# A change to a kernel

A Trainium2 kernel in Tile. Each change is traced through the code before it is run; then its result is given, and at the end why.

## The inputs

From the reference program:

~~~python
D_MODEL = 1024
BATCH = 1
SEQ = 1024
DEPTH = 1
DEC_BATCH = 8
DEC_SEQ = 4
PAST_LEN = 4096
PAGE_SIZE = 128
N_HEADS_A = 8
N_KV_A = 2
HD_A = 64
GROUP_A = N_HEADS_A // N_KV_A
WINDOW = 128
BLOCK = WINDOW
ROPE_THETA = 500000.0
ROPE_DIM = HD_A // 4
N_HEADS_R = 4
DK_R = 128
DV_R = 256
RET_CHUNK = 128
RET_THETA = 10000.0
D_FF = 3 * D_MODEL
CONV_W = 3
EPS = 1e-6
NEG_INF = -1e30
Q_A = N_HEADS_A * HD_A
KV_A = N_KV_A * HD_A
QK_R = N_HEADS_R * DK_R
V_R = N_HEADS_R * DV_R
D_IN = Q_A + 2 * KV_A + 2 * QK_R + 2 * V_R + 2 * D_MODEL
kernel_name = 'hybrid_swa_sink_retention_convffn_step'
_drawn_inputs = setup_inputs
def setup_inputs(seed: int = 0) -> dict:
    key = jax.random.key(seed)
    ks = jax.random.split(key, 20)
    F2 = 2 * D_FF
    def nrm(k, shape, scale):
        return jax.random.normal(k, shape, jnp.float32) * scale
    return {
        'x_prompt': nrm(ks[0], (BATCH, SEQ, D_MODEL), 1.0),
        'x_sample': nrm(ks[1], (DEC_BATCH, DEC_SEQ, D_MODEL), 1.0),
        'cache_k': nrm(ks[2], (DEPTH, DEC_BATCH, WINDOW, N_KV_A, HD_A), 1.0),
        'cache_v': nrm(ks[3], (DEPTH, DEC_BATCH, WINDOW, N_KV_A, HD_A), 1.0),
        'state_ret': nrm(ks[4], (DEPTH, DEC_BATCH, N_HEADS_R, DK_R, DV_R), 0.3),
        'state_conv': nrm(ks[5], (DEPTH, DEC_BATCH, CONV_W - 1, F2), 1.0),
        'w_in': nrm(ks[6], (DEPTH, D_MODEL, D_IN), D_MODEL ** -0.5),
        'attn_sinks': nrm(ks[7], (DEPTH, N_HEADS_A), 0.5),
        'w_a_proj': nrm(ks[8], (DEPTH, Q_A, D_MODEL), Q_A ** -0.5),
        'w_r_proj': nrm(ks[9], (DEPTH, V_R, D_MODEL), V_R ** -0.5),
        'w_o': nrm(ks[10], (DEPTH, D_MODEL, D_MODEL), D_MODEL ** -0.5),
        'g_pre_mix': 1.0 + nrm(ks[11], (DEPTH, D_MODEL), 0.05),
        'g_post_mix': 1.0 + nrm(ks[12], (DEPTH, D_MODEL), 0.05),
        'g_pre_ffn': 1.0 + nrm(ks[13], (DEPTH, D_MODEL), 0.05),
        'g_post_ffn': 1.0 + nrm(ks[14], (DEPTH, D_MODEL), 0.05),
        'w_up': nrm(ks[15], (DEPTH, D_MODEL, F2), D_MODEL ** -0.5),
        'conv_w': nrm(ks[16], (DEPTH, CONV_W, F2), CONV_W ** -0.5),
        'conv_b': nrm(ks[17], (DEPTH, F2), 0.01),
        'w_down': nrm(ks[18], (DEPTH, D_FF, D_MODEL), D_FF ** -0.5),
    }
def setup_inputs(seed=0):
    import zlib
    import numpy as np
    out = dict(_drawn_inputs(seed))
    spreads = {}
    factors = {'attn_sinks': 22.64, 'conv_b': 6.899}
    for name, (base, spread) in spreads.items():
        noise = np.random.default_rng([zlib.crc32(name.encode()), seed]).standard_normal(out[name].shape)
        drawn = base * np.exp(spread * noise) if base else spread * noise
        out[name] = __import__('jax').numpy.asarray(drawn.astype(out[name].dtype))
    for name, factor in factors.items():
        out[name] = (out[name] * factor).astype(out[name].dtype)
    return out
~~~

## The kernel

This version passes the check below. Parts that the changes do not touch are left out, as marked.

~~~python
import itertools
import numpy as np
from contextlib import ExitStack
import concourse.bass as bass
import concourse.tile as tile
from concourse import mybir
from concourse.masks import make_identity
F32 = mybir.dt.float32
F32R = mybir.dt.float32r
U32 = mybir.dt.uint32
AF = mybir.ActivationFunctionType
ALU = mybir.AluOpType
AX = mybir.AxisListType
PSUM = bass.MemoryType.PSUM
DRAM = bass.MemoryType.DRAM
P = 128
D = 1024
KD = D // P
SEQ = 1024
NB = 8
DB, DS = 8, 4
NS = DB * DS
T = NS + SEQ
SMP = 8
CHUNKS = [(0, 288), (288, 384), (672, 384)]
CTILES = [(8, 0, 1), (2, 3, 4), (5, 6, 7)]
LCHUNKS = [(0, 416), (416, 384), (800, 256)]
LTILES = [(8, 0, 1, 2), (3, 4, 5), (6, 7)]
PAST = 4096
DFF = 3072
F2 = 2 * DFF
NPAIR = DFF // P
SLICE = 4
EPS = 1e-6
NEG = -1e30
Q0, K0, V0, QR0, KR0, VR0, GR0, GA0, GM0 = (
    0, 512, 640, 768, 1280, 1792, 2816, 3840, 4864)
GAMMA = [1.0 - 2.0 ** (-5 - h) for h in range(4)]
DK_SCALE = 128.0 ** -0.5
def rows(tt):
    return NS if tt == SMP else P
def cols(tt):
    return slice(0, NS) if tt == SMP else slice(NS + P * tt, NS + P * tt + P)
def constants():
    f = np.float32
    pos = np.concatenate([np.tile(PAST + np.arange(DS), DB), np.arange(SEQ)]).astype(f)
# ... lines 47 to 55 left out
    rcos, rsin = np.cos(th).astype(f), np.sin(th).astype(f)
# ... lines 57 to 88 left out
A_SHUF = [i + 8 if i < 8 else (i - 8 if i < 16 else i) for i in range(32)]
R_SHUF = [i ^ 1 for i in range(32)]
NPRE = 3
N_T = 16
NGR = 3
NG1 = 3
NLAST = 2
A11, A12, A22, S1, S2, S3, S4 = range(7)
PORD = (A11, A12, S2, S3, A22, S1, S4)
HW = T // 4
ROWS_A22 = [(0, NS), (NS, P), (NS + P, HW - NS - P), (2 * HW + 8, P), (2 * HW + 8 + P, P)]
ROWS_S4 = [(HW, P), (HW + P, P), (2 * HW - 8, 16)]
LASTP = [(0, 136, [(3 * HW, 8), (3 * HW + 8, P)]), (136, 128, [(3 * HW + 136, P)])]
NU = 6 * DB
UW = NU + 2 + SEQ
def trunk(ctx, tc, I, O):
    nc = tc.nc
    mult, add, sub = ALU.mult, ALU.add, ALU.subtract
    V, S, G, TE = nc.vector, nc.scalar, nc.gpsimd, nc.tensor
    ld, st = nc.sync, nc.gpsimd
    def pool(name, bufs=1, stack=None, side="right", **kw):
        if stack is not None:
            kw.update(side=side, reuse_waits="tile")
        return (stack or ctx).enter_context(tc.tile_pool(name=name, bufs=bufs, **kw))
    w_in, w_up, w_down = I["w_in"][0], I["w_up"][0], I["w_down"][0]
# ... lines 114 to 116 left out
    gm_d = dram.tile([2 * KD, P, T], F32, name="gm_d")
    a_d = dram.tile([KD, P, T], F32, name="a_d")
    z_d = dram.tile([4, P, 7, 2, HW], F32, name="z_d")
    r_d = dram.tile([4, 1, P, KD, 2 * P], F32, name="r_d")
    new_d = dram.tile([2, NS, P], F32, name="new_d")
    x2_d = dram.tile([NB + 1, P, D], F32, name="x2_d")
    h_d = dram.tile([NPAIR, P, T], F32, name="h_d")
    t_d = dram.tile([NPAIR // 2, P, 4, 2, HW], F32, name="t_d")
    s_d = dram.tile([4, 3, P, KD, 2 * P], F32, name="s_d")
    cst = pool("cst")
    sml = pool("sml", 4)
    wraw = pool("wraw", 2)
    wsp = pool("wsp", 3)
    x_stack, t_stack, ps_stack, tr_stack, at_stack = (ExitStack() for _ in range(5))
    xpool = pool("xpool", stack=x_stack, side="left")
    tpool = pool("tpool", N_T, stack=t_stack, side="left")
    def ppool(name, bufs, stack):
        return pool(name, bufs, stack=stack, side="left", space=PSUM)
    pmm = ppool("pmm", 2, ps_stack)
    pa = ppool("pa", 3, ps_stack)
    pb = ppool("pb", 2, ps_stack)
    pc1 = ppool("pc1", 1, ps_stack)
    def TT(name, shape=(P, T), dt=F32):
        return tpool.tile(list(shape), dt, name=name, tag="T")
    gt_stack, rt_stack, ph_stack = ExitStack(), ExitStack(), ExitStack()
    gpool = pool("gpool", 2, stack=gt_stack)
    rpool = pool("rpool", 3, stack=rt_stack)
    def RT(name):
        return rpool.tile([P, 384], F32, name=name, tag="rope")
    def GT(name):
        return gpool.tile([P, 384], F32, name=name, tag="stage")
    def pin(ins):
        tc.keep_in_program_order(ins)
    PIN = [False]
    def pinned(ins):
        if PIN[0]:
            pin(ins)
    def psum(pl, tag, dt=F32):
        return pl.tile([P, 512], dt, name="ps_" + tag, tag=tag)
    def ps_mm():
        return psum(pmm, "mm")
    def ps_a(dt=F32):
        return psum(pa, "a", dt)
    def ps_b(dt=F32):
        return psum(pb, "b", dt)
    def ps_c(dt=F32):
        return psum(pc1, "c", dt)
    def ps_8(j=0):
        return psum(p8, "mt"[j])
    def ps_t():
        return ps_8(1)
    ident = cst.tile([P, P], F32, name="ident")
    make_identity(nc, ident)
    mhalf = cst.tile([P, 16], F32, name="mhalf")
    G.memset(mhalf, -0.5)
    X = (xpool.tile([P, KD, T], F32R, name="xh"), xpool.tile([P, KD, T], F32R, name="xl"))
    def f32(ap):
        return ap.bitcast(F32)
    def ew(eng, out, in0, in1, op):
        if eng is V:
            pinned(V.scalar_tensor_tensor(out=out, in0=in0, scalar=1.0, in1=in1, op0=mult, op1=op))
        else:
            eng.tensor_tensor(out=out, in0=in0, in1=in1, op=op)
    def split(hi, lo, src, eng=None):
        pinned(S.copy(out=hi, in_=src))
        ew(eng or V, lo, src, f32(hi), sub)
    def weights(k, n, parts, where=None, eng=None, later=None):
        raw = wraw.tile([P, k, n], F32, name="w_raw", tag="raw")
        for dst, src in parts:
            ld.dma_start(out=dst(raw), in_=src)
        if where is not None:
            tag = {"tag": "T"} if where is tpool else {"bufs": 2}
            hi = where.tile([P, k, n], F32R, name="w_hiT", **tag)
            lo = where.tile([P, k, n], F32R, name="w_loT", **tag)
        else:
            hi = wsp.tile([P, k, n], F32R, name="w_hi", tag="hi")
            lo = wsp.tile([P, k, n], F32R, name="w_lo", tag="lo")
# ... lines 194 to 199 left out
        return hi, lo
    def wcols(w, c0, n, r0=0, k=KD, **kw):
        src = w[r0:r0 + k * P, c0:c0 + n].rearrange("(k p) n -> p k n", p=P)
        return weights(k, n, [(lambda r: r, src)], **kw)
    def mm3(ps, wh, wl, xh, xl, start, stop, **kw):
        TE.matmul(ps, wh, xh, start=start, stop=False, **kw)
        TE.matmul(ps, wh, xl, start=False, stop=False, **kw)
        TE.matmul(ps, wl, xh, start=False, stop=stop, **kw)
    def sample_cols(t):
        for i in range(2):
            G.tensor_copy(out=t[:, :, NS * i:NS * i + NS], in_=X[i][:, :, 0:NS])
    def halves_of(t):
        return t.rearrange("p (j x c) -> p j x c", j=2, x=2)
    def actX(k, c0, n):
        return X[0][:, k, c0:c0 + n], X[1][:, k, c0:c0 + n]
    def gemm_chunk(w, act, c0, n, nk=KD, n0=0, ps=None):
        wh, wl = w
        ps = ps_mm() if ps is None else ps
        for k in range(nk):
            xh, xl = act(k, c0, n)
            mm3(ps[:, :n], wh[:, k, n0:n0 + P], wl[:, k, n0:n0 + P], xh, xl, k == 0, k == nk - 1)
        return ps[:, :n]
    def gemm(w, act, evac, nk=KD, n0=0):
        for ci, (c0, n) in enumerate(CHUNKS):
            evac(ci, c0, n, gemm_chunk(w, act, c0, n, nk, n0))
    def rsqrt_mean(ss, n, r, c):
        ms = sml.tile([P, 16], F32, name="ms")
        pinned(V.tensor_scalar(out=ms[:r, :c], in0=ss, scalar1=1.0 / n, scalar2=EPS, op0=mult, op1=add))
        rs = sml.tile([P, 16], F32, name="rs")
        G.tensor_tensor(out=rs[:r, :c], in0=ms[:r, :c], in1=mhalf[:r, :c], op=ALU.pow)
        return rs[:r, :c]
    def quad_sums(w, d, m, pt, kk, q):
        q = q[:, :, :2 * P]
        for u in range(2):
            r0, c0 = 1024 * pt + 512 * kk, (m + 4 * u) * P
            pin(ld.dma_start(out=q[:, :, u * P:u * P + P],
                             in_=w[r0:r0 + 512, c0:c0 + P].rearrange("(k p) n -> p k n", p=P)))
        a11, a12, a21, a22 = (q[:, r::2, u * P:u * P + P] for u in range(2) for r in range(2))
        ew(V, a22, a21, a22, add)
        ew(V, a21, a11, a21, sub)
        ew(V, a11, a22, a11, sub)
        ew(V, a12, a12, a11, sub)
        st.dma_start(out=d[m, pt, :, 4 * kk:4 * kk + 4], in_=q)
    def down_sums(n, q):
        quad_sums(w_down, s_d, n // 6, n // 2 % 3, n % 2, q)
    def quad_weights(raw, w, d, p, c, pt):
# ... lines 246 to 254 left out
        hi = wsp.tile([P, KD, P], F32R, name="w_hi", tag="hi")
        lo = wsp.tile([P, KD, P], F32R, name="w_lo", tag="lo")
        split(hi, lo, raw)
        return hi, lo
    def load_x(dst, tt):
        return ld.dma_start(out=dst, in_=xs_in if tt == SMP else xp[tt * P:(tt + 1) * P, :])
    def to_X(src, tt, psf, qs=None):
        n, c = rows(tt), cols(tt)
        per = min(KD, 512 // n)
        for q in range(KD // per) if qs is None else qs:
            ps = psf()
            for k in range(per):
                TE.transpose(ps[:, k * n:(k + 1) * n],
                             src[:, (per * q + k) * P:(per * q + k + 1) * P], ident[:n, :n])
            v = ps[:, :per * n].rearrange("p (k t) -> p k t", k=per)
            split(X[0][:, per * q:per * q + per, c], X[1][:, per * q:per * q + per, c], v)
    def bcast(vec, name):
        t = TT(name, (P, D))
        ld.dma_start(out=t, in_=vec.partition_broadcast(P))
        return t
    def rope(ps, c0, n, mask, cosT, sinT, out):
        sh = RT("sh")
        V.stream_shuffle(sh[:, :n], ps, mask)
        t1 = RT("t1") if out is None else out
        V.tensor_tensor(out=t1[:, :n], in0=ps, in1=cosT[:, c0:c0 + n], op=mult)
        V.tensor_tensor(out=sh[:, :n], in0=sh[:, :n], in1=sinT[:, c0:c0 + n], op=mult)
        V.tensor_tensor(out=t1[:, :n], in0=t1[:, :n], in1=sh[:, :n], op=add)
        return t1[:, :n]
    def norm_load(tt):
        xt = (TT("xt", (P, D)) if tt in (SMP, 0, 1) else p0.tile([P, D], F32, name="xt", bufs=2))[:rows(tt)]
        pin(load_x(xt, tt))
        return xt
    def norm_square(xt):
        n = xt.shape[0]
        xn = p0.tile([P, D], F32, name="xn", bufs=3)[:n]
        ss = sml.tile([P, 1], F32, name="ss")[:n]
        pinned(S.activation(xn, xt, AF.Square, accum_out=ss))
        return xn, ss
    def norm_scale(xn, xt, r, g, n=slice(0, D)):
        pinned(V.scalar_tensor_tensor(out=xn[:, n], in0=xt[:, n], scalar=r, in1=g, op0=mult, op1=mult))
    def norm_in(tt, xt=None):
        n = rows(tt)
        xt = norm_load(tt) if xt is None else xt
        xn, ss = norm_square(xt)
        norm_scale(xn, xt, rsqrt_mean(ss, D, n, 1), g_pre[:n])
        PIN[0] = False
        to_X(xn, tt, ps_a)
    attp = pool("attp", 1, stack=at_stack)
    p0 = pool("p0", 1, stack=ph_stack)
    g_row = p0.tile([1, D], F32, name="g_row")
    one = p0.tile([1, P], F32, name="one")
    V.memset(one, 1.0)
    x8 = norm_load(SMP)
    pin(ld.dma_start(out=g_row, in_=I["g_pre_mix"][0].partition_broadcast(1)))
    x0, x1 = norm_load(0), norm_load(1)
    g_pre = p0.tile([P, D], F32, name="g_pre")
# ... lines 311 to 314 left out
    kv8 = attp.tile([P, 2, 2, P], F32, name="kv8")
    kT8 = attp.tile([P, NS], F32, name="kT8")
    qs8 = attp.tile([P, 2, 4, NS], F32, name="qs8")
    G.memset(qs8, 0.0)
    halves = (slice(0, 64), slice(64, 128))
    def ev_k(ci, c0, n, ps):
        t = rope(ps, c0, n, A_SHUF, acos, asin, None)
        for v in range(2):
# ... lines 323 to 327 left out
        if ci != 1:
# ... lines 329 to 333 left out
            S.copy(out=kv8[:, 0, 1 - ci // 2, :], in_=ps2[:, :P])
    def ev_v(ci, c0, n, ps):
        t = RT("vT")[:, :n]
        S.copy(out=t, in_=ps)
# ... lines 338 to 352 left out
    def q_weights(j, **kw):
        def src(c0):
            return w_in[:, c0:c0 + 64].rearrange("(k p) n -> p k n", p=P)
        return weights(KD, P, [(lambda r: r[:, :, 0:64], src(64 * j)),
                               (lambda r: r[:, :, 64:128], src(256 + 64 * j))], **kw)
    def ev_q(j):
        def ev(ci, c0, n, ps):
            t = rope(ps, c0, n, A_SHUF, acos, asin, None)
            for v in range(2):
                a, b = halves[v], halves[1 - v]
                q = qS[j][v]
                S.activation(q[a, c0:c0 + n], t[a], AF.Copy, scale=0.125)
                V.scalar_tensor_tensor(out=q[b, c0:c0 + n], in0=t[a], scalar=0.125,
                                       in1=f32(q[a, c0:c0 + n]), op0=mult, op1=sub)
                if ci == 0:
                    S.activation(qs8[a, v, j, :], t[a, 0:NS], AF.Copy, scale=0.125)
        return ev
    def ev_gm(m):
        def ev(ci, c0, n, ps):
            t = GT("gstage")[:, :n]
            S.copy(out=t, in_=ps)
            st.dma_start(out=gm_d[m, :, c0:c0 + n], in_=t)
        return ev
    kS = [[TT("kS%d%d" % (s, v), dt=F32R) for v in range(2)] for s in range(2)]
    vS = [TT("vS%d" % v, (P, NB, P), F32R) for v in range(2)]
    qS = [[TT("qS%d%d" % (j, v), dt=F32R) for v in range(2)] for j in range(2)]
# ... lines 379 to 384 left out
    for t, nm in ((acos, "acos"), (asin, "asin")):
        for b in (0, 64):
            ld.dma_start(out=t[b:b + 16], in_=I[nm])
    PIN[0] = True
    hs = (slice(0, 512), slice(512, D))
    def gain(hf):
        pin(S.copy(out=g_pre[:, hs[hf]], in_=gps[hf]))
    xn8, ss8 = norm_square(x8)
    r8 = rsqrt_mean(ss8, D, NS, 1)
# ... lines 394 to 412 left out
    for tt in CTILES[1]:
        norm_in(tt)
    units.append((q_weights(0, eng=G), ev_q(0)))
    units.append((q_weights(1, where=tpool, eng=G), ev_q(1)))
    for ci, (c0, n) in enumerate(CHUNKS):
        for tt in CTILES[2] if ci == 1 else ():
            norm_in(tt)
        for w, ev in units:
            ev(ci, c0, n, gemm_chunk(w, actX, c0, n))
    ph_stack.close()
    ap = pool("ap", 1, stack=ph_stack)
    def AT(name, shape, dt=F32, **kw):
        return ap.tile(list(shape), dt, name=name, **kw)
    up = AT("up", (P, 2, P), U32)
    tri = AT("tri", (P, 1, P))
    dS = [AT("dS%d" % v, (P, NB - 1, P), F32R) for v in range(2)]
    dv = AT("dv", (P, NB - 1, P), tag="ph", bufs=2)
    V.tensor_tensor(out=dv, in0=vraw[:, 1:], in1=vraw[:, :NB - 1], op=sub)
    for v in range(2):
        a, b = halves[v], halves[1 - v]
        split(dS[v][:, :, a], dS[v][:, :, b], dv[:, :, a])
    negt = AT("negt", (P, 1, 1))
    ld.dma_start(out=up, in_=I["up"])
    ld.dma_start(out=tri, in_=I["tri"])
    G.memset(negt, NEG)
    sink = AT("sink", (P, 8))
    sinkc = AT("sinkc", (P, 2))
    sinks = I["attn_sinks"][0]
    ld.dma_start(out=sink, in_=sinks.partition_broadcast(P))
    for g in range(4):
        G.tensor_copy(out=sinkc[32 * g:32 * g + 32, :], in_=sink[32 * g:32 * g + 32, g::4])
    for s, nm in enumerate("kv"):
        st.dma_start(out=O[nm + "_prompt"][0, 0].rearrange("r k d -> r (k d)"), in_=kv8[:, s, 0, :])
        dst = O[nm + "_sample"][0].rearrange("b r k d -> b r (k d)")
        st.dma_start(out=new_d[s], in_=kv8[:NS, s, 1, :])
        st.dma_start(out=dst[:, P - DS:P, :], in_=new_d[s].rearrange("(b t) c -> b t c", t=DS))
    def attn_pair(jp, blk):
        c = cols(blk)
        comb = AT("comb", (P, 4, P + 1), bufs=2)
        G.tensor_copy(out=comb[:, :, P:].rearrange("p (v j) o -> p v (j o)", v=2),
                      in_=sink.rearrange("p (v a j) -> p a v j", v=2, a=2)[:, jp])
        for v in range(2):
            ps = ps_a().rearrange("p (j s) -> p j s", j=2)
            kc = slice(c.start - P, c.stop) if blk else slice(c.start, c.stop + P)
            for jj in range(2):
                q = qS[2 * jp + jj][v][:, c]
                for s in range(2):
                    TE.matmul(ps[:, jj, :], q, kS[s][v][:, kc], start=s == 0, stop=s == 1)
            cj = comb[:, 2 * v:2 * v + 2, :P]
            cur = ps[:, :, P:] if blk else ps[:, :, :P]
            S.copy(out=cj, in_=cur)
            V.copy_predicated(out=cj, mask=up, data=ps[:, :, :P] if blk else negt.broadcast_to([P, 2, P]))
        negm = sml.tile([P, 4], F32, name="negm")
        V.tensor_reduce(out=negm, in_=comb, axis=AX.X, op=ALU.max, negate=True)
        den = sml.tile([P, 4], F32, name="den")
        for h in range(4):
            S.activation(comb[:, h, :], comb[:, h, :], AF.Exp, bias=negm[:, h:h + 1],
                         accum_out=den[:, h:h + 1])
        V.reciprocal(out=den, in_=den)
        for h in range(4):
            S.mul(comb[:, h, :P], comb[:, h, :P], den[:, h:h + 1])
        pt = ps_b()
        for h in range(4):
            TE.transpose(pt[:, h * P:(h + 1) * P], comb[:, h, :P], ident)
        ph = AT("ph", (P, 2, 4, P), F32R, bufs=2)
        split(ph[:, 0], ph[:, 1], pt.rearrange("p (h q) -> p h q", h=4))
        if blk:
            pc = AT("pc", (P, 2, 4, P), F32R, bufs=2)
            for s in range(2):
                V.tensor_tensor(out=pc[:, s], in0=f32(ph[:, s]), in1=tri.broadcast_to([P, 4, P]), op=mult)
        po = ps_c().rearrange("p (v g q) -> p v g q", v=2, g=2)
        tmp = AT("pvt", (P, 2, P))
        for v in range(2):
            ops = [(vS[v][:, blk - 1, :], ph), (dS[v][:, blk - 1, :], pc)] if blk else [(vS[v][:, 0, :], ph)]
            for i, (w, pr) in enumerate(ops):
                for s in range(2):
                    TE.matmul(po[:, v], w, pr[:, s, 2 * v:2 * v + 2, :],
                              start=i == 0 and s == 0, stop=i == len(ops) - 1 and s == 1)
            a, b = halves[v], halves[1 - v]
            S.copy(out=tmp[a], in_=po[b, v])
            V.tensor_tensor(out=tmp[a], in0=po[a, v], in1=tmp[a], op=add)
        for jj in range(2):
            split(qS[2 * jp + jj][0][:, c], qS[2 * jp + jj][1][:, c], tmp[:, jj])
    for j in range(2, 4):
        qS.append([TT("qS%d%d" % (j, v), dt=F32R) for v in range(2)])
    for blk in range(NB):
        attn_pair(0, blk)
    for m in range(NG1):
        gemm(wcols(w_in, GA0 + m * P, P), actX, ev_gm(m))
    for j in (2, 3):
        gemm(q_weights(j), actX, ev_q(j))
    for blk in range(NB):
        attn_pair(1, blk)
    for m in range(NG1, 4):
        gemm(wcols(w_in, GA0 + m * P, P), actX, ev_gm(m))
    smask, cvt, ckT = TT("smask"), TT("cvt", (P, DB, P)), TT("ckT", (P, DB * P))
    ld.dma_start(out=smask, in_=I["smask"])
    ld.dma_start(out=cvt, in_=I["cache_v"][0].rearrange("b r k d -> r b (k d)"))
    ld.dma_start(out=ckT, in_=I["ckT"])
    o8 = AT("o8", (P, P), tag="o8")
    pT9 = AT("pT9", (P, P), tag="pvt")
    G.memset(pT9, 0.0)
    for v in range(2):
        sc = TT("sc", (P, T + 1))
        lq = qs8[:, v].rearrange("p g t -> p (g t)")
        for c0, n, rhs in ((0, 512, ckT[:, 0:512]), (512, 512, ckT[:, 512:]), (SEQ, NS, kT8)):
            ps = ps_a()
            TE.matmul(ps[:, :n], lq, rhs, start=True, stop=True)
            V.tensor_tensor(out=sc[:, c0:c0 + n], in0=ps[:, :n], in1=smask[:, c0:c0 + n], op=add)
        G.tensor_copy(out=sc[:, T:], in_=sinkc[:, v:v + 1])
        negm = sml.tile([P, 1], F32, name="negm8")
        V.tensor_reduce(out=negm, in_=sc, axis=AX.X, op=ALU.max, negate=True)
        den = sml.tile([P, 4], F32, name="den")[:, :1]
        S.activation(sc, sc, AF.Exp, bias=negm, accum_out=den)
        V.reciprocal(out=den, in_=den)
        V.tensor_scalar(out=sc, in0=sc, scalar1=den, scalar2=None, op0=mult)
        pT = AT("pT", (P, DB, P), tag="pc", bufs=2)
        for q in range(2):
            ps = ps_b()
            for i in range(4):
                TE.transpose(ps[:, i * P:(i + 1) * P], sc[:, (4 * q + i) * P:(4 * q + i + 1) * P], ident)
            S.copy(out=pT[:, 4 * q:4 * q + 4, :], in_=ps.rearrange("p (b q) -> p b q", q=P))
        ps = ps_b()
        TE.transpose(ps[:NS, :P], sc[:, SEQ:T], ident)
        S.copy(out=pT9[:NS, :], in_=ps[:NS, :P])
        a = halves[v]
        po = ps_c()
        for b in range(DB):
            TE.matmul(po[a, :P], cvt[:, b, a], pT[:, b, :], start=b == 0, stop=False)
        TE.matmul(po[a, :P], kv8[:, 1, 1, a], pT9, start=False, stop=True)
        S.copy(out=o8[a], in_=po[a, :P])
    for j in range(4):
        split(qS[j][0][:, 0:NS], qS[j][1][:, 0:NS], o8[:, NS * j:NS * j + NS])
    ph_stack.close()
    wap = pool("wap", 1, stack=ph_stack)
    ta = {p: [wap.tile([P, 2, 2, HW], F32R, name="ta%d%d" % (p, i)) for i in range(2)]
          for p in (S2, S3, A22)}
    def head_sums(kk):
        a, b = ([[f32(halves_of(qS[u][i]))[:, :, x] for x in range(2)] for i in range(2)]
                for u in (kk, kk + 2))
        t1, t3, t2, t4 = (t.rearrange("p (q j c) -> p q j c", q=2, j=2)[:, q]
                          for t in (TT("ts"), TT("ts")) for q in range(2))
        for t, (h1, h0), (l1, l0) in ((t1, (a[0][1], a[0][0]), (a[1][1], a[1][0])),
                                      (t3, (b[0][1], a[0][1]), (b[1][1], a[1][1]))):
            ew(V, t, h1, h0, sub)
            ew(V, t4, l1, l0, sub)
            ew(V, t, t, t4, add)
        split(*(halves_of(q)[:, :, 1] for q in qS[kk]), t1)
        ew(V, t2, b[0][1], t1, sub)
        ew(V, t2, t2, b[1][1], add)
        ew(V, t4, b[0][0], t2, sub)
        ew(V, t4, t4, b[1][0], add)
        for p, t in ((S2, t2), (S3, t3), (A22, t4)):
            split(ta[p][0][:, kk], ta[p][1][:, kk], t)
    for kk in range(2):
        head_sums(kk)
    for m in range(4, KD + NGR):
        gemm(wcols(w_in, GA0 + m * P, P), actX, ev_gm(m))
    def a_op(p, j, kk):
        if p in ta:
            return [t[:, kk, j] for t in ta[p]]
        r, half = {A11: (0, 0), A12: (1, 0), S1: (0, 1), S4: (1, 1)}[p]
        return [halves_of(t)[:, j, half] for t in qS[2 * r + kk]]
    def a_load(m):
        raw = wraw.tile([P, 4, 2, P], F32, name="w_raw", tag="raw")
        for u in range(2):
            for d in range(2):
                c0 = (m + 4 * u) * P
                src = w_a[256 * d:256 * d + 256, c0:c0 + P].rearrange("(g d) n -> d g n", d=64)
                ld.dma_start(out=raw[64 * d:64 * d + 64, :, u], in_=src)
        return raw
    def a_weights(raw):
        (a11, a12), (a21, a22) = ([raw[:, 2 * k:2 * k + 2, u] for k in range(2)] for u in range(2))
        s1, s2 = (wap.tile([P, 2, P], F32, name="s%d" % q) for q in range(2))
        n, two = 0, None
        def sp(src):
            nonlocal n, two
            if n % 2 == 0:
                nm = ("hi", "lo")[n // 2 % 2]
                two = wsp.tile([P, 2, 2, 2, P], F32R, name="w_" + nm, tag=nm)
            t = two[:, n % 2]
            n += 1
            split(t[:, 0], t[:, 1], src)
            return t
        yield sp(a11)
        ew(V, s1, a21, a22, add)
        ew(V, s2, s1, a11, sub)
        yield sp(s2)
        yield sp(a12)
        ew(V, a21, a11, a21, sub)
        yield sp(a21)
        yield sp(a22)
        yield sp(s1)
        ew(V, a12, a12, s2, sub)
        yield sp(a12)
    def a_pair(m):
        ws = a_weights(a_load(m))
        gts, cs = [], []
        for u in range(2):
            gt = TT("gm")
            ld.dma_start(out=gt, in_=gm_d[m + 4 * u])
            S.activation(gt, gt, AF.Sigmoid)
            gts.append(gt)
        cs = [TT("ca") for _ in range(2)]
        bk = {}
        for p in (A11, S2, A12, S3, A22, S1, S4):
            t = next(ws)
            for j in range(2):
                b, first = {A11: (0, True), A12: (0, False), S2: (1, True), S3: (1, False),
                            A22: (2, True), S1: (3, True), S4: (3, False)}[p]
                if first:
                    bk[b, j] = (ps_mm, ps_b, ps_a, ps_a)[b]()[:, :HW]
                ps = bk[b, j]
                for kk in range(2):
                    xh, xl = a_op(p, j, kk)
                    mm3(ps, t[:, 0, kk], t[:, 1, kk], xh, xl, first and kk == 0, kk == 1,
                        skip_group_check=not first)
                c11, c12, c21, c22 = (halves_of(c)[:, j, x] for c in cs for x in range(2))
                if p == A11:
                    S.copy(out=c22, in_=ps)
                elif p == S2:
                    V.tensor_tensor(out=c12, in0=ps, in1=c22, op=add)
                elif p == A12:
                    S.copy(out=c11, in_=ps)
                elif p == S3:
                    V.tensor_tensor(out=c22, in0=ps, in1=c22, op=add)
                elif p == A22:
                    V.tensor_tensor(out=c21, in0=ps, in1=c22, op=add)
                elif p == S1:
                    V.tensor_tensor(out=c22, in0=ps, in1=c22, op=add)
                else:
                    V.tensor_tensor(out=c12, in0=ps, in1=c12, op=add)
            if p in (S1, S4):
                u = int(p == S1)
                ew(V, cs[u], cs[u], gts[u], mult)
                st.dma_start(out=a_d[m + 4 * u], in_=cs[u])
    for m in range(4):
        a_pair(m)
    rcos, rsin = TT("rcos"), TT("rsin")
    ld.dma_start(out=rcos, in_=I["rcos"])
    ld.dma_start(out=rsin, in_=I["rsin"])
    def ret_qk(h):
        out = []
        for nm, base in (("qr", QR0), ("kr", KR0)):
            t = TT(nm)
            def ev(ci, c0, n, ps):
                rope(ps, c0, n, R_SHUF, rcos, rsin, t[:, c0:c0 + n])
            gemm(wcols(w_in, base + P * h, P), actX, ev)
            out.append(t)
        return out
    for nm in "kv":
        pin(st.dma_start(out=O[nm + "_sample"][0].rearrange("b r k d -> b r (k d)")[:, 0:P - DS, :],
                         in_=I["cache_" + nm][0].rearrange("b r k d -> b r (k d)")[:, DS:P, :]))
    ph_stack.close()
    at_stack.close()
    rp = pool("rp", 1, stack=ph_stack)
    def ST(name, shape, dt=F32, **kw):
        return rp.tile(list(shape), dt, name=name, **kw)
    osc = ST("osc", (P, 2, 4))
    kdec = ST("kdec", (P, 2, 4))
    bm = ST("bm", (P, DB))
    for nm, t in (("osc", osc), ("kdec", kdec), ("bm", bm)):
        ld.dma_start(out=t, in_=I[nm])
    xs8 = ST("xs8", (P, KD, 2 * NS), F32R)
    sample_cols(xs8)
    def rep(a):
        return a.rearrange("p (o t) -> p o t", o=1).broadcast_to([P, 4, NS])
    def z_sums(h, z, j):
        (b11, b12), (b21, b22) = ([halves_of(t)[:, j, x] for x in range(2)] for t in z)
        t1, t2, t3, t4 = (q[:, i] for q in (ST("zt", (P, 4, HW)),) for i in range(4))
        ew(V, t1, b12, b11, sub)
        ew(V, t3, b22, b12, sub)
        ew(V, t2, b22, t1, sub)
        ew(V, t4, b21, t2, sub)
        for i, t in enumerate((t1, t2, t3, t4)):
            st.dma_start(out=z_d[h, :, 3 + i, j], in_=t)
    for h in range(4):
        gL, gS = float(GAMMA[h] ** 128), float(GAMMA[h] ** 4)
        dm = ST("dm", (P, 2, P))
        ld.dma_start(out=dm, in_=I["dmask"][:, h])
        qr, kr = ret_qk(h)
        r8 = ST("r8", (P, 2, P))
        for i, t in enumerate((qr, kr)):
            S.copy(out=r8[:, i, :].rearrange("p (o t) -> p o t", o=4), in_=rep(t[:, 0:NS]))
        gt = [TT("gate%d" % e) for e in range(2)]
        for e in range(2):
            def ev(ci, c0, n, ps):
                S.activation(gt[e][:, c0:c0 + n], ps, AF.Silu)
            gemm(wcols(w_in, GR0 + 256 * h + P * e, P), actX, ev)
        vr = [[TT("vr", (P, 4, 256), F32R) for _ in range(2)] for _ in range(2)]
        v8 = ST("v8", (P, 256), F32R)
        wv = [wcols(w_in, VR0 + 256 * h, 256, 512 * i, 4) for i in range(2)]
        for tt in [SMP] + list(range(NB)):
            ps = ps_mm()[:, :256]
# ... lines 707 to 715 left out
            if tt == SMP:
                vs = ST("vs8", (P, 256), tag="o", bufs=3)[:NS]
                S.copy(out=vs, in_=ps[32:64])
                V.tensor_tensor(out=vs, in0=ps[0:32], in1=vs, op=add)
# ... lines 720 to 723 left out
            else:
                split(vr[0][tt // 4][:, tt % 4], vr[1][tt // 4][:, tt % 4], ps)
        def finish(o, tt):
            s, n, c = int(tt == SMP), rows(tt), cols(tt)
            g = osc[:n, s, h:h + 1]
            ssq = sml.tile([P, 1], F32, name="ss")[:n]
            junk = ST("junk_r", (P, 256), mybir.dt.bfloat16)[:n]
            S.activation(junk, o, AF.Square, scale=g, accum_out=ssq)
            r = rsqrt_mean(ssq, 256, n, 1)
            V.tensor_scalar(out=r, in0=r, scalar1=g, scalar2=None, op0=mult)
            V.tensor_scalar(out=o, in0=o, scalar1=r, scalar2=None, op0=mult)
            ps = ps_c()
            for e in range(2):
                TE.transpose(ps[:, e * P:e * P + n], o[:, e * P:(e + 1) * P], ident[:n, :n])
            for e in range(2):
                V.tensor_tensor(out=gt[e][:, c], in0=ps[:, e * P:e * P + n], in1=gt[e][:, c], op=mult)
        ps = ps_a()
        TE.matmul(ps[:, :P], r8[:, 1, :], r8[:, 0, :], start=True, stop=True)
        TE.transpose(ps[:, P:2 * P], r8[:, 1, :], ident)
        t8 = ST("t8", (P, 2, P), tag="o", bufs=3)
        V.tensor_tensor(out=t8[:, 0], in0=ps[:, :P], in1=dm[:, 1], op=mult)
        S.mul(t8[:, 1], ps[:, P:2 * P], kdec[:, 1, h:h + 1])
        h8 = ST("h8", (P, 3, P), F32R)
        S.copy(out=h8[:, 0:2], in_=t8)
        V.tensor_tensor(out=h8[64:, 0:2], in0=t8[64:], in1=f32(h8)[64:, 0:2], op=sub)
        S.copy(out=h8[:, 2], in_=r8[:, 0])
        V.tensor_tensor(out=h8[:, 2, NS:2 * NS], in0=r8[:, 0, NS:2 * NS], in1=f32(h8)[:, 2, NS:2 * NS],
                        op=sub)
# ... lines 752 to 780 left out
        V.tensor_tensor(out=os8[0:32], in0=os8[0:32], in1=t9[0:32], op=add)
# ... lines 782 to 828 left out
        st.dma_start(out=z_d[h, :, 2], in_=ho[:, :, 1])
    ZP = [(r, j, half) for j in range(2) for half in range(2) for r in range(2)]
    ZN = [0, 1, 2, 3, 4, 5, 6, 7, 0, 1, 2, 3, 6, 7]
    def z_place(n):
        r, j, half = ZP[ZN[n]]
        c = (2 * j + half) * HW
        return [x[:, 4 * r:4 * r + 4, c:c + HW] for x in X]
    def load_z(n, raw):
        if n >= 2 * len(PORD):
            return
        p, j = PORD[n // 2], n % 2
        op = {A11: 0, A12: 1, S4: 2, S1: 3, S2: 4, S3: 5, A22: 6}[p]
        nk = 3 if p in (A11, A12) else 4
        st.dma_start(out=raw[:, :nk], in_=z_d[:nk, :, op, j].rearrange("k p c -> p k c"))
        split(*(x[:, :nk] for x in z_place(n)), raw[:, :nk])
        if nk == 3:
            split(*(x[:, 3] for x in z_place(n)), halves_of(gt[op])[:, j, 0])
# ... lines 846 to 848 left out
    for ci, (c0, n) in enumerate(CHUNKS):
# ... lines 850 to 862 left out
    def load_zt(n):
        load_z(n, tr.tile([P, 4, HW], F32, name="t%d" % (n % 3)))
    for n in range(4, 8):
        load_zt(n)
    def merge(m, half):
        ga = [gpool.tile([P, 2, HW], F32, name=q) for q in ("g_in", "a_in")]
        for t, d in zip(ga, (gm_d[KD + m], a_d[m])):
            ld.dma_start(out=t, in_=halves_of(d)[:, :, half])
        S.activation(ga[0], ga[0], AF.Sigmoid)
        v = halves_of(Gr[m])[:, :, half]
        V.tensor_tensor(out=v, in0=v, in1=ga[0], op=mult)
        V.tensor_tensor(out=v, in0=v, in1=ga[1], op=add)
# ... lines 875 to 891 left out
    def merged_to_X(half):
        for j in range(2):
            c = (2 * j + half) * HW
            for k in range(KD):
                split(X[0][:, k, c:c + HW], X[1][:, k, c:c + HW], Gr[k][:, c:c + HW])
    wo, zb = [], {}
    for pi, p in enumerate(PORD):
        first = p not in (A12, S3, S4)
        for c in range(2):
            hi, lo = quad_weights(wraw.tile([P, KD, P], F32, name="w_raw", tag="raw"), w_r, r_d, p, c, 0)
# ... lines 902 to 925 left out
    def quad(j, r, half, a, b):
        c = (2 * j + half) * HW
        return [f32(x)[:, 4 * r:4 * r + 4, c + a:c + b] for x in X]
    def combos(j, a, b):
        b11, b12, b21, b22 = (quad(j, r, half, a, b) for r in range(2) for half in range(2))
        if j not in raws:
            raws[j] = [tr.tile([P, 4, HW], F32, name="t%d" % q) for q in range(3)]
        t2, t3, t = [x[:, :, a:b] for x in raws[j]]
        ew(V, t3, b22[0], b12[0], sub)
        ew(V, t, b22[1], b12[1], sub)
        ew(V, t3, t3, t, add)
        ew(V, t2, t3, b11[0], add)
        ew(V, t2, t2, b11[1], add)
        ew(V, t, b21[0], t2, sub)
        ew(V, t, t, b21[1], add)
    for tt in [0, 4, SMP, 1, 2, 3, 5, 6, 7]:
# ... lines 942 to 947 left out
        s2 = sml.tile([P, 2], F32, name="s2")[:r_]
# ... lines 949 to 965 left out
        V.tensor_tensor(out=s2[:, 0:1], in0=s2[:, 0:1], in1=s2[:, 1:2], op=add)
# ... lines 967 to 971 left out
        V.tensor_tensor(out=xt, in0=xt, in1=o, op=add)
        st.dma_start(out=x2_d[tt, :r_], in_=xt)
        s1 = sml.tile([P, 1], F32, name="ss")[:r_]
        S.activation(o, xt, AF.Square, accum_out=s1)
        r = rsqrt_mean(s1, D, r_, 1)
        V.scalar_tensor_tensor(out=o, in0=xt, scalar=r, in1=g_ffn[:r_], op0=mult, op1=mult)
# ... lines 978 to 987 left out
    u3p.tile([P, 208], F32, name="below_u", bufs=1)
    fup = pool("fup", 2, stack=f_stack, side="left")
    ex = {(p, j): epool.tile([P, 2, 4, HW], F32R, name="ex%d%d" % (p, j), tag="ex")
          for p, j in ((S2, 0), (S3, 0), (A22, 0), (S2, 1), (S3, 1), (A22, 1))}
    NSPL = [0]
    def w_split(src, eng):
        NSPL[0] += 1
        if NSPL[0] % 7 == 0:
            t = wsum.tile([P, 8, P], F32R, name="w7x")
        else:
            t = wsp.tile([P, 8, P], F32R, name="w7", tag=("hi", "lo")[NSPL[0] % 7 % 2])
        S.copy(out=t[:, 0:4], in_=src)
        ew(eng, t[:, 4:8], src, f32(t)[:, 0:4], sub)
        return t
    def up_weights(i):
        r = []
        for e, m in enumerate((i, NPAIR + i)):
            q = (2 * i + e) % 3
            raw = (u3p if q == 2 else wraw).tile([P, KD, P], F32, name="w_raw", tag="raw")
            ld.dma_start(out=raw, in_=w_up[:, m * P:m * P + P].rearrange("(k p) n -> p k n", p=P))
            r.append(raw)
        return r[0][:, 0:4], r[0][:, 4:8], r[1][:, 0:4], r[1][:, 4:8]
    def up_split(ws):
        a11, a12, a21, a22 = ws
        s1, s2 = [wsum.tile([P, 4, P], F32, name="s%d" % q) for q in range(2)]
# ... lines 1013 to 1023 left out
    def extra(j, a, b):
        t2, t3, t = [x[:, :, a:b] for x in raws[j]]
        for p, src in ((S2, t2), (S3, t3), (A22, t)):
            split(ex[p, j][:, 0, :, a:b], ex[p, j][:, 1, :, a:b], src)
    def t1(j, out, eng):
        t2, b22 = raws[j][0], quad(j, 1, 1, 0, HW)
        ew(eng, out, b22[0], t2, sub)
        ew(eng, out, out, b22[1], add)
    def to_b12(j, src):
        c = (2 * j + 1) * HW
        split(X[0][:, 0:4, c:c + HW], X[1][:, 0:4, c:c + HW], src)
    fconst = fcp.tile([P, 1056], F32, name="fconst")
# ... lines 1036 to 1038 left out
    ld.dma_start(out=fconst[:, :192], in_=I["cwT"])
    ld.dma_start(out=fconst[:, 192:960], in_=I["ctxT"])
    def xop(p, j, k):
        if (p, j) in ex:
            return ex[p, j][:, 0, k], ex[p, j][:, 1, k]
        r, half = {A11: (0, 0), A12: (1, 0), S1: (0, 1), S4: (1, 1)}[p]
        c = (2 * j + half) * HW
        return X[0][:, 4 * r + k, c:c + HW], X[1][:, 4 * r + k, c:c + HW]
    def smp(a):
        return a.rearrange("p (b t) -> p b t", t=DS)
    def u_dst(u, g, j, half):
        a = (2 * j + half) * HW
        return u[:, g, NU + 2 + max(a - NS, 0):NU + 2 + a + HW - NS]
    def u_tile(i):
        u = fup.tile([P, 2, UW], F32, name="u_ext")
        us = u[:, :, :NU].rearrange("p g (b x) -> p g b x", x=6)
        G.memset(u[:, :, NU:NU + 2], 0.0)
        for g in range(2):
            G.tensor_copy(out=us[:, g, :, 0:2], in_=csn[:, g, i, :].rearrange("p (b w) -> p b w", w=2))
        return u, us
    def evict(u, us, g, j, half, ps):
        if j == half == 0:
            S.copy(out=us[:, g, :, 2:6], in_=smp(ps[:, :NS]))
            ps = ps[:, NS:]
        S.copy(out=u_dst(u, g, j, half), in_=ps)
    ahead = {}
    def prepare(i):
        ws = up_split(up_weights(i))
        u, us = u_tile(i)
        ahead[i] = itertools.chain([next(ws) for _ in range(NPRE)], ws), u, us
# ... lines 1069 to 1102 left out
    XS = []
# ... lines 1104 to 1108 left out
    NH = 6 * len(PORD)
    def load_h(n):
# ... lines 1111 to 1120 left out
        raw = tr.tile([P, 4, HW], F32, name="t%d" % (n % 3))[:, :nk]
        st.dma_start(out=raw, in_=src[:nk].rearrange("k p c -> p k c"))
# ... lines 1123 to 1126 left out
    def conv(i, u, us):
# ... lines 1128 to 1130 left out
        cs = []
        for g in range(2):
            c = fp.tile([P, T], F32, name="c_out", bufs=3)
# ... lines 1134 to 1151 left out
        st.dma_start(out=h_d[i], in_=cs[1])
        g = hprev.pop()
        t23, t41 = (tr.tile([P, 4, HW], F32, name="t%d" % q) for q in range(2))
# ... lines 1155 to 1161 left out
    def eight(i):
        u, us = u_tile(i)
        for g in range(2):
            w = wcols(w_up, (g * NPAIR + i) * P, P)
            for j in range(2):
                for half in range(2):
                    ps = gemm_chunk(w, actX, (2 * j + half) * HW, HW, ps=ps_8(j))
                    evict(u, us, g, j, half, ps)
        return u, us
    plain = [eight(0)]
    extra(0, 0, HW)
    tmp = fp.tile([P, T], F32, name="c_out", bufs=3).rearrange("p (k x) -> p k x", k=4)
# ... lines 1174 to 1181 left out
    LOADS = {A11: (0, 1), S1: (2, 3), A12: (4, 5), S4: (6, 7)}
# ... lines 1183 to 1185 left out
    for i in range(len(plain), NPAIR):
# ... lines 1187 to 1192 left out
        if i < NPAIR - 2:
            down_sums(i - 2, tr.tile([P, 4, HW], F32, name="t2"))
        done = u
    def down_weights(p, c, pt):
        raw = (wraw if p == A11 and c == 0 else fd).tile([P, KD, P], F32, name="w_raw", tag="raw", bufs=2 if p == A11 and c == 0 else 4)
        return quad_weights(raw, w_down, s_d, p, c, pt)
    wfirst = [down_weights(A11, 0, pt) for pt in range(3)]
    conv(NPAIR - 1, *done)
    st.dma_start(out=O["conv_sT"], in_=fconst[:, 192:960])
    st.dma_start(out=O["conv_pT"], in_=fconst[:, 960:1056])
# ... lines 1203 to 1207 left out
    acc = {m: fd.tile([P, T], F32, name="acc%d" % m) for m in (4, 5, 6, 7, 0, 1, 2, 3)}
    def load_x2(r0, n):
        x2 = fd.tile([P, D], F32, name="x2", bufs=3)[:n]
        src = x2_d[SMP, :NS] if r0 == 0 else x2_d.rearrange("t p d -> (t p) d")[r0 - NS:r0 - NS + n]
        ld.dma_start(out=x2, in_=src)
        return x2
    def final(r0, n, x2, end=False):
        dst = ys if r0 == 0 else O["y_prompt"][0, r0 - NS:r0 - NS + n]
        y = fp.tile([P, D], F32, name="y", tag="c_out", bufs=3)[:n]
        s2 = sml.tile([P, 2], F32, name="s2")[:n]
# ... lines 1218 to 1225 left out
        V.tensor_tensor(out=s2[:, 0:1], in0=s2[:, 0:1], in1=s2[:, 1:2], op=add)
# ... lines 1227 to 1237 left out
    def norm(n, end=False):
        for _ in range(n):
            i = rdone[0]
            rdone[0] += 1
            final(*rws[i], x2s[i], end)
            if i + 3 < len(rws):
                x2s.append(load_x2(*rws[i + 3]))
    def C(m, u, j, half):
        c = (2 * j + half) * HW
        return acc[m + 4 * u][:, c:c + HW]
# ... lines 1248 to 1263 left out
        hi, lo = down_weights(p, c, pt) if w is None else w
# ... lines 1265 to 1278 left out
    for pi, p in enumerate(PORD[:-1]):
        if p == A22:
            g_pf = fd.tile([P, D], F32, name="g_pf")
# ... lines 1282 to 1307 left out
        V.tensor_tensor(out=c12, in0=banks[1, 1, 1], in1=c12, op=add)
# ... lines 1309 to 1314 left out
_INS = ["x_prompt", "x_sample", "cache_k", "cache_v", "state_ret", "state_conv", "w_in",
        "attn_sinks", "w_a_proj", "w_r_proj", "w_o", "g_pre_mix", "g_post_mix", "g_pre_ffn",
        "g_post_ffn", "w_up", "conv_w", "conv_b", "w_down"]
_OUTS = [("y_prompt", (1, 1024, 1024)), ("y_sample", (8, 4, 1024)),
# ... lines 1319 to 1322 left out
def build(arrays):
    import concourse.bacc as bacc
    nc = bacc.Bacc("TRN2", target_bir_lowering=False, num_devices=1)
    ins = {k: nc.dram_tensor("in_" + k, a.shape, mybir.dt.from_np(a.dtype),
                             kind="ExternalInput").ap() for k, a in arrays.items()}
    outs = {k: nc.dram_tensor("out_" + k, s, F32, kind="ExternalOutput").ap() for k, s in _OUTS}
    with tile.TileContext(nc, schedule_with_timeline_sim=True) as tc:
        with ExitStack() as ctx:
            trunk(ctx, tc, ins, outs)
    return nc
def lay_in(inputs):
    a = {k: np.ascontiguousarray(inputs[k]) for k in _INS}
    w = np.concatenate([a.pop("conv_w")[0], a.pop("conv_b")])
    a["cwT"] = np.ascontiguousarray(w.reshape(4, 2, NPAIR, P).transpose(3, 1, 0, 2).reshape(P, 192))
    c = a.pop("state_conv")[0].reshape(2 * DB, 2, NPAIR, P)
    a["ctxT"] = np.ascontiguousarray(c.transpose(3, 1, 2, 0).reshape(P, 768))
    a["ckT"] = np.ascontiguousarray(a["cache_k"][0].transpose(2, 3, 0, 1).reshape(P, DB * P))
    a.update(constants())
    return a
def lay_out(got):
    got["conv_prompt"] = got["conv_pT"].reshape(P, 2, F2 // P).transpose(1, 2, 0).reshape(1, 1, 2, F2)
    got["conv_sample"] = (got["conv_sT"].reshape(P, F2 // P, 2 * DB).transpose(2, 1, 0)
                          .reshape(1, DB, 2, F2))
    return tuple(np.ascontiguousarray(got[k]) for k in
                 ("y_prompt", "y_sample", "k_prompt", "v_prompt", "ret_prompt", "conv_prompt",
                  "k_sample", "v_sample", "ret_sample", "conv_sample"))
def kernel(**inputs):
    from concourse.bass_utils import run_bass_kernel_spmd
    arrays = lay_in(inputs)
    nc = build(arrays)
    r = run_bass_kernel_spmd(nc, [{"in_" + k: a for k, a in arrays.items()}], core_ids=[0])
    return lay_out({k: r.results[0]["out_" + k] for k, _ in _OUTS})
~~~

## The check

Each version is built for the chip and then run in the instruction-level simulator with its race detector on. The run must end, and the outputs must be finite and agree with the reference within bounds. A version can fail by a data race, a semaphore race, a deadlock, NaN or inf, wrong values, a read of memory that it has not written, or a refusal by the build. The simulator fills memory that was never written with NaN and refuses most reads of bytes that still belong to an earlier tile. Tile gives a tile its slot at its first write; tiles of one tag take their slots in the order in which the code first writes them, while other ready work may be reordered; a deadlock over slots is found when the kernel is built.

## Change 1, to the kernel above

~~~diff
--- before.py
+++ after.py
@@ -436,7 +436,7 @@
     ld.dma_start(out=tri, in_=I["tri"])
     G.memset(negt, NEG)
     sink = AT("sink", (P, 8))
-    sinkc = AT("sinkc", (P, 2))
+    sinkc = attp.tile([P, 2], F32, name="sinkc")
     sinks = I["attn_sinks"][0]
     ld.dma_start(out=sink, in_=sinks.partition_broadcast(P))
     for g in range(4):
@@ -505,6 +505,31 @@
         attn_pair(1, blk)
     for m in range(NG1, 4):
         gemm(wcols(w_in, GA0 + m * P, P), actX, ev_gm(m))
+    ta = {}
+    def head_sums(kk, j):
+        a, b = ([[f32(halves_of(qS[u][i]))[:, j, x] for x in range(2)] for i in range(2)]
+                for u in (kk, kk + 2))
+        ts = halves_of(TT("ts"))
+        t1, t3, t2, t4 = (ts[:, u, x] for u in range(2) for x in range(2))
+        for t, (h1, h0), (l1, l0) in ((t1, (a[0][1], a[0][0]), (a[1][1], a[1][0])),
+                                      (t3, (b[0][1], a[0][1]), (b[1][1], a[1][1]))):
+            ew(V, t, h1, h0, sub)
+            ew(V, t4, l1, l0, sub)
+            ew(V, t, t, t4, add)
+        split(*(halves_of(q)[:, j, 1] for q in qS[kk]), t1)
+        ew(V, t2, b[0][1], t1, sub)
+        ew(V, t2, t2, b[1][1], add)
+        ew(V, t4, b[0][0], t2, sub)
+        ew(V, t4, t4, b[1][0], add)
+        for p, t in ((S2, t2), (S3, t3), (A22, t4)):
+            split(ta[p][0][:, kk, j], ta[p][1][:, kk, j], t)
+    ph_stack.close()
+    ap = pool("ap2", 1, stack=ph_stack)
+    ta[S2] = [TT("ta%d%d" % (S2, i), (P, 2, 2, HW), F32R) for i in range(2)]
+    for p in (S3, A22):
+        ta[p] = [ap.tile([P, 2, 2, HW], F32R, name="ta%d%d" % (p, i)) for i in range(2)]
+    for kk in range(2):
+        head_sums(kk, 1)
     smask, cvt, ckT = TT("smask"), TT("cvt", (P, DB, P)), TT("ckT", (P, DB * P))
     ld.dma_start(out=smask, in_=I["smask"])
     ld.dma_start(out=cvt, in_=I["cache_v"][0].rearrange("b r k d -> r b (k d)"))
@@ -543,31 +568,23 @@
         S.copy(out=o8[a], in_=po[a, :P])
     for j in range(4):
         split(qS[j][0][:, 0:NS], qS[j][1][:, 0:NS], o8[:, NS * j:NS * j + NS])
-    ph_stack.close()
-    wap = pool("wap", 1, stack=ph_stack)
-    ta = {p: [wap.tile([P, 2, 2, HW], F32R, name="ta%d%d" % (p, i)) for i in range(2)]
-          for p in (S2, S3, A22)}
-    def head_sums(kk):
-        a, b = ([[f32(halves_of(qS[u][i]))[:, :, x] for x in range(2)] for i in range(2)]
-                for u in (kk, kk + 2))
-        t1, t3, t2, t4 = (t.rearrange("p (q j c) -> p q j c", q=2, j=2)[:, q]
-                          for t in (TT("ts"), TT("ts")) for q in range(2))
-        for t, (h1, h0), (l1, l0) in ((t1, (a[0][1], a[0][0]), (a[1][1], a[1][0])),
-                                      (t3, (b[0][1], a[0][1]), (b[1][1], a[1][1]))):
-            ew(V, t, h1, h0, sub)
-            ew(V, t4, l1, l0, sub)
-            ew(V, t, t, t4, add)
-        split(*(halves_of(q)[:, :, 1] for q in qS[kk]), t1)
-        ew(V, t2, b[0][1], t1, sub)
-        ew(V, t2, t2, b[1][1], add)
-        ew(V, t4, b[0][0], t2, sub)
-        ew(V, t4, t4, b[1][0], add)
-        for p, t in ((S2, t2), (S3, t3), (A22, t4)):
-            split(ta[p][0][:, kk], ta[p][1][:, kk], t)
     for kk in range(2):
-        head_sums(kk)
+        head_sums(kk, 0)
     for m in range(4, KD + NGR):
         gemm(wcols(w_in, GA0 + m * P, P), actX, ev_gm(m))
+    rcos, rsin = TT("rcos"), TT("rsin")
+    pin(ld.dma_start(out=rcos, in_=I["rcos"]))
+    pin(ld.dma_start(out=rsin, in_=I["rsin"]))
+    def ret_qk(h):
+        out = []
+        for nm, base in (("qr", QR0), ("kr", KR0)):
+            t = TT(nm)
+            def ev(ci, c0, n, ps):
+                rope(ps, c0, n, R_SHUF, rcos, rsin, t[:, c0:c0 + n])
+            gemm(wcols(w_in, base + P * h, P), actX, ev)
+            out.append(t)
+        return out
+    qk0 = ret_qk(0)
     def a_op(p, j, kk):
         if p in ta:
             return [t[:, kk, j] for t in ta[p]]
@@ -583,7 +600,7 @@
         return raw
     def a_weights(raw):
         (a11, a12), (a21, a22) = ([raw[:, 2 * k:2 * k + 2, u] for k in range(2)] for u in range(2))
-        s1, s2 = (wap.tile([P, 2, P], F32, name="s%d" % q) for q in range(2))
+        s1, s2 = (ap.tile([P, 2, P], F32, name="s%d" % q) for q in range(2))
         n, two = 0, None
         def sp(src):
             nonlocal n, two
@@ -610,7 +627,7 @@
         gts, cs = [], []
         for u in range(2):
             gt = TT("gm")
-            ld.dma_start(out=gt, in_=gm_d[m + 4 * u])
+            pin(ld.dma_start(out=gt, in_=gm_d[m + 4 * u]))
             S.activation(gt, gt, AF.Sigmoid)
             gts.append(gt)
         cs = [TT("ca") for _ in range(2)]
@@ -648,18 +665,6 @@
                 st.dma_start(out=a_d[m + 4 * u], in_=cs[u])
     for m in range(4):
         a_pair(m)
-    rcos, rsin = TT("rcos"), TT("rsin")
-    ld.dma_start(out=rcos, in_=I["rcos"])
-    ld.dma_start(out=rsin, in_=I["rsin"])
-    def ret_qk(h):
-        out = []
-        for nm, base in (("qr", QR0), ("kr", KR0)):
-            t = TT(nm)
-            def ev(ci, c0, n, ps):
-                rope(ps, c0, n, R_SHUF, rcos, rsin, t[:, c0:c0 + n])
-            gemm(wcols(w_in, base + P * h, P), actX, ev)
-            out.append(t)
-        return out
     for nm in "kv":
         pin(st.dma_start(out=O[nm + "_sample"][0].rearrange("b r k d -> b r (k d)")[:, 0:P - DS, :],
                          in_=I["cache_" + nm][0].rearrange("b r k d -> b r (k d)")[:, DS:P, :]))
@@ -690,7 +695,7 @@
         gL, gS = float(GAMMA[h] ** 128), float(GAMMA[h] ** 4)
         dm = ST("dm", (P, 2, P))
         ld.dma_start(out=dm, in_=I["dmask"][:, h])
-        qr, kr = ret_qk(h)
+        qr, kr = ret_qk(h) if h else qk0
         r8 = ST("r8", (P, 2, P))
         for i, t in enumerate((qr, kr)):
             S.copy(out=r8[:, i, :].rearrange("p (o t) -> p o t", o=4), in_=rep(t[:, 0:NS]))
~~~

### Trace

1. The hunks in order.
 - a) `sinkc` moves from pool `ap` to `attp` (8 bytes a partition, right side).
 - b) After the second attention pass comes a new `head_sums(kk, j)`. `ph_stack` is closed there and pool `ap2` opened. `ta[S2]` becomes two tiles of tag "T"; the `S3` and `A22` tiles go to `ap2`. `head_sums(kk, 1)` runs before the sample attention. Each call now has one `ts` tile instead of two.
 - c) The old `wap` pool and the old `head_sums` are removed. `head_sums(kk, 0)` stands after the sample attention. `rcos`, `rsin` (tag "T", pinned loads), `ret_qk` and `qk0 = ret_qk(0)` (two T tiles) are moved ahead of the `a_pair` loop.
 - d) `a_weights` takes `s1`, `s2` from `ap`.
 - e) The `gm` load in `a_pair` is pinned.
 - f) The old place of `rcos`, `rsin` and `ret_qk` is removed.
 - g) Head 0 of the retention loop uses `qk0`.

2. Does `sinkc` outlive its pool? It is written by `G.tensor_copy(out=sinkc[32 * g:...])` and read in the sample part by `in_=sinkc[:, v:v + 1]`, now after the `ph_stack.close()` that closes `ap`. `attp` sits on `at_stack`, which closes only after the `a_pair` loop and the cache copies. `sink` itself is last read by `attn_pair(1, 7)`, before the close. The lifetime holds.

3. Do later calls of `AT` land in a closed pool? `AT` calls `ap.tile(...)`, and `ap` is a variable of `trunk` that the diff rebinds to `ap2`. So `o8`, `pT9` and `pT` come from `ap2`. `ap2` holds four `ta` tiles (4 × 4224 = 16896 bytes), `s1` and `s2` (2 × 1024), `o8` 512, tag `pvt` 512 and tag `pc` 2 × 4096. The sum is 28160 bytes. The old `ap` held `up` 1024, `tri` 512, `dS` 2 × 3584, `ph` 2 × 4096, `comb` 2 × 2064, `pc` 2 × 4096, `pvt` 1024, `o8` 512: 30752 before the small tiles. The new pool is smaller than the one that fitted in the same place, and `attp` grows by only a few bytes, so space is no concern on the printed lines.

4. Is `head_sums(kk, 1)` early enough to miss data? `HW` is 1056 / 4 = 264, so j = 1 is columns 528 to 1055, and j = 0 is columns 0 to 527. Sample columns 0 to 31 are written later by `split(qS[j][0][:, 0:NS], ...)` and lie in j = 0 only. Columns 528 upwards are final after `attn_pair(1, 7)`. The j = 0 half runs after the sample split, so both halves see finished values.

5. Are the sums themselves unchanged? For one j, `t1` is (a[0][1] − a[0][0]) + (a[1][1] − a[1][0]), over hi and lo. It is split over `halves_of(q)[:, j, 1]` after `t3` has already read `a[0][1]` and `a[1][1]`. Then `t2 = b[0][1] - t1 + b[1][1]` and `t4 = b[0][0] - t2 + b[1][0]`, as before. The four pieces `ts[:, u, x]` are disjoint runs of 264 columns within a 1056-column tile. `ta[p][i][:, kk, j]` is [128, 264], and `a_op` reads `t[:, kk, j]`. All eight blocks per tile (kk, j, hi or lo) are written before use. The operands are VectorE and ScalarE on SBUF, starting at partition 0. Values and legality hold.

6. Do the T slots suffice up to the sample attention? `N_T = 16`. During the second pass 14 tiles are needed once `acos` and `asin` have seen their last rope: eight `qS`, four `kS`, two `vS`. `ts` and `ta[S2][0]` can take the two free slots; `ta[S2][1]` follows when `kS` or `vS` are released by attention, which needs no new T tile. Then come `ts` (kk = 1), `smask`, `cvt`, `ckT`, `sc`, `sc`. With the `ts` tiles finished this is 8 + 2 + 3 + 2 = 15. The stage can proceed.

7. `head_sums(kk, 0)`: persistent tiles are eight `qS` and two `ta[S2]`, 10 in all, plus a `ts` that dies after each call. The sample tiles also finish. The `GA0` gemms with m from 4 to 10 use `GT`, not T. Nothing blocks here.

8. `rcos` and `rsin` now take slots before `a_pair`. Their last readers are the ropes of `ret_qk(h)` for h = 1, 2, 3, so they stay held: 12. `qk0` writes `qr` and `kr`, whose reads stand in the h = 0 body (`in_=rep(t[:, 0:NS])`, with others possibly in left-out lines): 14.

9. `a_pair(0)` by hand. `gt = TT("gm")` is written twice by `ld.dma_start(out=gt, in_=gm_d[m + 4 * u])`: slots 15 and 16. Next comes `cs = [TT("ca") for _ in range(2)]`; at A11 with j = 0, `S.copy(out=c22, in_=ps)` makes the first write to `cs[1]`, which needs slot 17, and A12's `S.copy(out=c11, in_=ps)` needs slot 18. Can any of the 16 be released first?
 - `qS`: `a_op` returns `qS[2 * r + kk]`, both hi and lo, with r in {0, 1} and kk in {0, 1}, for A11, A12, S1 and S4, in every m to 3. All eight are held.
 - `ta[S2]`: read at S2 in every m to 3. Both are held.
 - `gm`: last read by `ew(V, cs[u], cs[u], gts[u], mult)`, which needs `cs`. Both are held.
 - `rcos`, `rsin`: needed by heads 1 to 3, whose `qr` and `kr` are T tiles first written after every `ca`. Both are held.

10. Could `qr` and `kr` leave early by reordering the head 0 body ahead? Even the first read of them writes `r8` in `rp`, opened after `ph_stack.close()` and `at_stack.close()`. Suppose that space were free and all their reads ran early: both releases would give exactly 16 with the `ca` tiles, so this needs a check. For prompt retention, products of the `qr`/`kr` blocks must meet `vr`, which are T tiles written after all the `ca` and `gm` tiles of four pairs; some of those lines are left out. The `gate` tiles also stand ahead of `vr` in tag order. Independently, `rp` overlays the right-side space of `ap2`, where `ta[S3]`, `ta[A22]`, `s1` and `s2` are read until m = 3, and `attp`. An early release of both before the first `ca` is therefore not available in any plausible layout. Moreover the releases are generated from all accessors of the tile, in program order the h = 0 body, well past the pair loop.

11. Cross-check with the version before. In its pair loop only the eight `qS` were persistent, since `ta` lay in `wap` and `rcos` came later: 8 + 4 = 12, with four slots to spare for the next pair. The change adds six persistent tiles, making 14 + 4 = 18 against 16. The count is independent of left-out lines.

12. Remaining places. The pinned `gm` and `rcos` loads restrict order but do not give slots. `qr, kr = ret_qk(h) if h else qk0` unpacks a list of two correctly. The PSUM banks of `ret_qk(0)` go through `ps_mm`, whose two slots cycle with each gemm. No race shows.

13. Weighing: the sums, lifetimes and space close, but the T tag cannot hold the pair loop. `ca` waits for a slot that only work depending on `ca`, or on the end of the pair loop, can free. This is a cycle over slots, certain on every order of that tag, and would be met when the kernel is built, before any value is compared.

Verdict before the run: it deadlocks (chance of passing: 4 in 100).

### Result

The version deadlocked.

~~~text
DeadlockException: Deadlock detected!
Tile w_raw_3821 (needed by I-3822, InstDMACopy from kernel.py::599) is waiting for a slot of tag 'raw' of pool 'wraw' (bufs=2); all of that tag's slots are held by w_raw_3527, w_raw_3674.
Tile ca_3392 (needed by I-3405, InstTensorCopy from kernel.py::649) is waiting for a slot of tag 'T' of pool 'tpool' (bufs=16); all of that tag's slots are held by gm_3385, gm_3388, kr_3283, qS00_142, qS01_143, qS10_144, qS11_145, qS20_871, qS21_872, qS30_873, qS31_874, qr_3186, rcos_3182, rsin_3183, ta40_2365, ta41_2366.
Tile w_hi_3689 (needed by I-3690, InstTensorCopy from kernel.py::181) is waiting for a slot of tag 'hi' of pool 'wsp' (bufs=3); all of that tag's slots are held by w_hi_3468, w_hi_3542, w_hi_3615.
Tile w_lo_3655 (needed by I-3656, InstTensorCopy from kernel.py::181) is waiting for a slot of tag 'lo' of pool 'wsp' (bufs=3); all of that tag's slots are held by w_lo_3434, w_lo_3508, w_lo_3581.
Tile ps_a_3497 (needed by I-3498, InstMatmult from kernel.py::205) is waiting for a slot of tag 'a' of pool 'pa' (bufs=3); all of that tag's slots are held by ps_a_3471, ps_a_3479, ps_a_3489.
Tile ps_mm_3545 (needed by I-3546, InstMatmult from kernel.py::205) is waiting for a slot of tag 'mm' of pool 'pmm' (bufs=2); all of that tag's slots are held by ps_mm_3398, ps_mm_3406.
Tile ps_b_3565 (needed by I-3566, InstMatmult from kernel.py::205) is waiting for a slot of tag 'b' of pool 'pb' (bufs=2); all of that tag's slots are held by ps_b_3418, ps_b_3426.
If the tiles on a line above must be live at the same time, raise bufs= for their tag or give some of them another tag.
  line 1357, in kernel: nc = build(arrays)
  line 1334, in build: with tile.TileContext(nc, schedule_with_timeline_sim=True) as tc:
~~~

## Trying a fix

Step 9 found this: tag 'T' has bufs=16, all held when ca_3392, the `cs[1]` of the `c22` copy, asks; two `ca` tiles make 18. The moved `rcos`, `rsin` lines set it off. Two slots must come free; reloading both tables after the pairs keeps `qk0` early and `ap2` unchanged.

~~~diff
--- before.py
+++ after.py
@@ -666,4 +666,7 @@
     for m in range(4):
         a_pair(m)
+    rcos, rsin = TT("rcos"), TT("rsin")
+    ld.dma_start(out=rcos, in_=I["rcos"])
+    ld.dma_start(out=rsin, in_=I["rsin"])
     for nm in "kv":
         pin(st.dma_start(out=O[nm + "_sample"][0].rearrange("b r k d -> b r (k d)")[:, 0:P - DS, :],
~~~

The first tables now die with the ropes of `qk0`, so each pair holds eight `qS`, two `ta`, `qr`, `kr`, two `gm` and two `ca`: exactly 16. `ret_qk` finds the rebound tables for heads 1 to 3, and head 0 holds the same T tiles as the passing kernel. There is no slot to spare in the pair loop, and a space fault in `ap2` or a left-out use could still show, but both seem unlikely. Chance of passing: 87 in 100.

The patched version passed the check.

The run confirms that the pair loop fits in 16 T slots; the patched version was not run on a chip. The patch cures the fault and keeps the early `qk0`. It costs a second load each of `rcos` and `rsin` and leaves no spare slot, so the next pair's `gm` loads wait for tiles of the pair before. "The moved `rcos`, `rsin` lines set it off" is false: they alone make 8 + 2 + 4 = 14; `ta[S2]` and `qk0` also count.

## Why change 1 failed

The deciding rule is that a tile takes its slot at its first write, and that a full tag waits for the release of an earlier tile. It comes from the stated check, and the message shows the wait. Before the change, the `ta` tiles lay in `wap`, and `rcos`, `rsin`, `qr` and `kr` were first written after the pair loop, so four slots stayed free.

On a chip. The build stops while the instructions are being ordered, so no program exists and nothing reaches a chip.

The trace in hindsight. Steps 8, 9 and 11 decided it.

Step 9 is false in "A12's `S.copy(out=c11, in_=ps)` needs slot 18": the order is A11, S2, A12, so `cs[0]` is first written at S2 by `V.tensor_tensor(out=c12, in0=ps, in1=c22, op=add)`. Step 5 is false in "All eight blocks per tile (kk, j, hi or lo)": a tile has four, and a hi/lo pair eight.

Step 10 rested partly on left-out retention lines and on a guess about "any plausible layout". The message settles that doubt, since it names `qr` and `kr` as holders. The deadlock did not test the sums and lifetimes of steps 2 to 5. The patched version leaves those lines as they were and passed.

To carry over. When tiles of a shared tag are made earlier or kept longer across a loop, count at each first write inside the loop the new tile and every tile of the tag that was first written before it and whose last use cannot run before that write, and compare the total with `bufs`.
